# A change to a kernel

A Trainium2 kernel in Tile. Each change is traced through the code before it is run; then its result is given, and at the end why.

## The inputs

From the reference program:

~~~python
D_MODEL = 1024
BATCH = 1
SEQ = 512
DEPTH = 2
N_A = DEPTH // 2
N_B = DEPTH - N_A
N_HEADS = 16
HEAD_DIM = D_MODEL // N_HEADS
CONV_W = 3
D_FF = 2816
Q_BLOCK = 128
EPS = 1e-6
kernel_name = "yoco_shortconv_fox_hybrid"
_drawn_inputs = setup_inputs
def setup_inputs(seed: int = 0) -> dict:
    key = jax.random.key(seed)
    ks = jax.random.split(key, 17)
    f32 = jnp.float32
    out_scale = (2 * DEPTH) ** -0.5
    def nrm(k, shape, scale):
        return jax.random.normal(k, shape, f32) * scale
    def gain(k, shape):
        return 1.0 + 0.02 * jax.random.normal(k, shape, f32)
    x = nrm(ks[0], (BATCH, SEQ, D_MODEL), 1.0)
    attn_norm = gain(ks[1], (DEPTH, D_MODEL))
    ffn_norm = gain(ks[2], (DEPTH, D_MODEL))
    a_w_in = nrm(ks[3], (N_A, D_MODEL, 3 * D_MODEL), D_MODEL ** -0.5)
    a_conv = nrm(ks[4], (N_A, CONV_W, D_MODEL), CONV_W ** -0.5)
    a_w_out = nrm(ks[5], (N_A, D_MODEL, D_MODEL), out_scale * D_MODEL ** -0.5)
    kv_norm = gain(ks[6], (D_MODEL,))
    w_kvf = jnp.concatenate([
        nrm(ks[7], (D_MODEL, 2 * D_MODEL), D_MODEL ** -0.5),
        nrm(ks[8], (D_MODEL, N_HEADS), 0.1 * D_MODEL ** -0.5),
    ], axis=1)
    b_f = jax.random.uniform(ks[9], (N_HEADS,), f32, 1.0, 6.0)
    k_norm = gain(ks[10], (HEAD_DIM,))
    b_w_qg = nrm(ks[11], (N_B, D_MODEL, 2 * D_MODEL), D_MODEL ** -0.5)
    q_norm = gain(ks[12], (N_B, HEAD_DIM))
    b_w_out = nrm(ks[13], (N_B, D_MODEL, D_MODEL), out_scale * D_MODEL ** -0.5)
    ffn_w_up = nrm(ks[14], (DEPTH, D_MODEL, 2 * D_FF), D_MODEL ** -0.5)
    ffn_conv = nrm(ks[15], (DEPTH, CONV_W, D_FF), CONV_W ** -0.5)
    ffn_w_down = nrm(ks[16], (DEPTH, D_FF, D_MODEL), out_scale * D_FF ** -0.5)
    return {"x": x, "attn_norm": attn_norm, "ffn_norm": ffn_norm,
            "a_w_in": a_w_in, "a_conv": a_conv, "a_w_out": a_w_out,
            "kv_norm": kv_norm, "w_kvf": w_kvf, "b_f": b_f, "k_norm": k_norm,
            "b_w_qg": b_w_qg, "q_norm": q_norm, "b_w_out": b_w_out,
            "ffn_w_up": ffn_w_up, "ffn_conv": ffn_conv, "ffn_w_down": ffn_w_down}
def setup_inputs(seed=0):
    import zlib
    import numpy as np
    out = dict(_drawn_inputs(seed))
    spreads = {}
    factors = {'attn_norm': 3.323,
     'ffn_norm': 5.113,
     'kv_norm': 25.968,
     'k_norm': 24.21,
     'q_norm': 29.185}
    for name, (base, spread) in spreads.items():
        noise = np.random.default_rng([zlib.crc32(name.encode()), seed]).standard_normal(out[name].shape)
        drawn = base * np.exp(spread * noise) if base else spread * noise
        out[name] = __import__('jax').numpy.asarray(drawn.astype(out[name].dtype))
    for name, factor in factors.items():
        out[name] = (out[name] * factor).astype(out[name].dtype)
    return out
~~~

## The kernel

This version passes the check below. Parts that the changes do not touch are left out, as marked.

~~~python
from contextlib import ExitStack
import concourse.bass as bass
import concourse.tile as tile
from concourse import mybir
from concourse._compat import with_exitstack
F32 = mybir.dt.float32
F32R = mybir.dt.float32r
BF16 = mybir.dt.bfloat16
AF = mybir.ActivationFunctionType
ALU = mybir.AluOpType
PSUM = bass.MemoryType.PSUM
DRAM = bass.MemoryType.DRAM
P = 128
T = 512
D = 1024
KT = D // P
HT = T // 2
H = 16
NP = H // 2
HD = 64
DFF = 2816
JT = DFF // P
NB = T // P
EPS = 1e-6
PG = {"mix": 0, "ffn0": 8, "kv": 16, "attn": 24, "ffn1": 32}
PC_A = 40
PC_F = (64, 64 + 66)
PC_QN = 196
PC_KN = 197
PC_BF = 198
NPAR = 208
C_ID = 0
C_MASK = 128
C_E = 256
C_ET = 384
NCST = 384 + 1024
@with_exitstack
def trunk(ctx: ExitStack, tc: tile.TileContext, x_t, a_in, a_out, up0, down0, wk, wv, wf, wqg, b_out,
          up1, down1, par, cst, out_t):
    nc = tc.nc
    const = ctx.enter_context(tc.tile_pool(name="const", bufs=1))
    big = ctx.enter_context(tc.tile_pool(name="big", bufs=52))
    misc = ctx.enter_context(tc.tile_pool(name="misc", bufs=8))
    small = ctx.enter_context(tc.tile_pool(name="small", bufs=3))
    raws_ = ctx.enter_context(tc.tile_pool(name="raw", bufs=4))
    sums_ = ctx.enter_context(tc.tile_pool(name="sum", bufs=4))
    wide = ctx.enter_context(tc.tile_pool(name="wide", bufs=10))
    banks = {n: ctx.enter_context(tc.tile_pool(name=n, bufs=b, space=PSUM))
             for n, b in (("mm", 2), ("st", 4), ("at", 2))}
    dram = ctx.enter_context(tc.tile_pool(name="dram", bufs=1, space=DRAM))
    count = [0]
    def new(pool, tag, shape, dtype, **kw):
        count[0] += 1
        return pool.tile(shape, dtype, tag=tag, name=f"{tag}_{count[0]}", **kw)
    def G(dtype=F32):
        return new(big, "g", [P, T], dtype)
    def M(dtype=F32):
        return new(misc, "m", [P, T], dtype)
    def W(dtype=F32):
        return new(wide, "w", [P, 2 * T], dtype)
    def R():
        return new(raws_, "raw", [P, 2 * T], F32)
    def S():
        return new(sums_, "sum", [P, 2 * T], F32)
    turn = [0]
    def bank(name):
        return new(banks[name], name, [P, T], F32)
    def mmps():
        turn[0] += 1
        return bank(("mm", "mm", "st", "st", "st", "st")[turn[0] % 6])
    pr = const.tile([P, NPAR], F32, tag="pr", name="pr")
    cs = const.tile([P, C_ET], F32, tag="cs", name="cs")
    x = [G() for _ in range(KT)]
    ones = const.tile([P, P], F32R, tag="ones", name="ones")
    nc.vector.memset(ones.bitcast(F32), 1.0)
    busy = G(F32R)
    nc.vector.memset(busy.bitcast(F32), 0.0)
    idle = bank("at")
    one1 = const.tile([P, 16], F32, tag="one1", name="one1")
    nc.vector.memset(one1, 1.0)
    ident = cs[:, C_ID:C_ID + P]
    def parts(raw, n):
        hi, lo = W(F32R), W(F32R)
        nc.scalar.copy(out=hi[:, :n], in_=raw[:, :n])
        nc.vector.tensor_tensor(out=lo[:, :n], in0=raw[:, :n], in1=hi[:, :n].bitcast(F32), op=ALU.subtract)
        return [(hi[:, c:c + P], lo[:, c:c + P]) for c in range(0, n, P)]
    def weights(src, k0, k1):
        for c0 in range(k0, k1, 8):
            n = (min(k1, c0 + 8) - c0) * P
            raw = R()
            nc.sync.dma_start(out=raw[:, :n], in_=src[:, c0 * P:c0 * P + n])
            yield from parts(raw, n)
    def mac(ps, lh, rh, first, last):
        for h in range(2):
            f = slice(h * T // 2, (h + 1) * T // 2)
            go, end = first and h == 0, last and h == 1
            nc.tensor.matmul(ps[:, f], lhsT=lh[0], rhs=rh[0][:, f], start=go, stop=False, skip_group_check=True)
            nc.tensor.matmul(ps[:, f], lhsT=lh[0], rhs=rh[1][:, f], start=False, stop=False, skip_group_check=True)
            nc.tensor.matmul(ps[:, f], lhsT=lh[1], rhs=rh[0][:, f], start=False, stop=end, skip_group_check=True)
    def gemm(src, xs, k0=0):
        ps = mmps()
        nk = len(xs)
        for k, w in enumerate(weights(src, k0, k0 + nk)):
            mac(ps, w, xs[k], k == 0, k == nk - 1)
        return ps
    def gemm2(srcs, xs, hold=1, k0=0):
        pss, kept = [], []
        nk = len(xs)
        for src in srcs:
            ps = mmps()
            late = []
            for k, w in enumerate(weights(src, k0, k0 + nk)):
                if k < nk - hold:
                    mac(ps, w, xs[k], k == 0, False)
                else:
                    late.append((k, w))
            pss.append(ps)
            kept.append(late)
        for ps, late in zip(pss, kept):
            for k, w in late:
                mac(ps, w, xs[k], False, k == nk - 1)
        return pss
    def split(src, hi=None, lo=None, eng=None):
        hi = hi if hi is not None else G(F32R)
        lo = lo if lo is not None else G(F32R)
        nc.scalar.copy(out=hi, in_=src)
        (eng or nc.vector).tensor_tensor(out=lo, in0=src, in1=hi.bitcast(F32), op=ALU.subtract)
        return hi, lo
    def scaled_split(src, gain):
        hi, lo = G(F32R), G(F32R)
        chain["split"] = nc.scalar.activation(out=hi, in_=src, func=AF.Copy, scale=gain)
        chain["low"] = nc.vector.scalar_tensor_tensor(out=lo, in0=src, scalar=gain, in1=hi.bitcast(F32),
                                                      op0=ALU.mult, op1=ALU.subtract)
        return hi, lo
    chain = {}
    def ordered(ins, to):
        if to is not None:
            tc.add_manual_dep(ins.ins, to.ins.name,
                              mybir.DependencyInfo(mybir.DependencyClass.NoSync, mybir.DependencyReason.DATA),
                              reason="table set")
        return ins
    def use_exp_ln():
        ins = nc.scalar.preload_act_table_set("natural_log_exp_and_others")
        chain["set"] = ordered(ins, chain.get("silu"))
    def act_el(**kw):
        chain["exp"] = ordered(nc.scalar.activation(**kw), chain["set"])
    def act_silu(**kw):
        chain["silu"] = ordered(nc.scalar.activation(**kw), chain.get("exp"))
    def rsqrt(out, v, n, tmp):
        a, b = tmp
        act_el(out=a[:n], in_=v[:n], func=AF.Ln)
        act_el(out=a[:n], in_=a[:n], func=AF.Exp, scale=-0.5)
        nc.scalar.activation(out=b[:n], in_=a[:n], func=AF.Square)
        nc.vector.scalar_tensor_tensor(out=b[:n], in0=v[:n], scalar=-0.5, in1=b[:n], op0=ALU.mult, op1=ALU.mult)
        nc.vector.scalar_tensor_tensor(out=out[:n], in0=b[:n], scalar=1.5, in1=a[:n], op0=ALU.add, op1=ALU.mult)
    class Norm:
        def __init__(self, gain):
            self.gain = PG[gain]
            self.acc = None
            self.xs = []
        def add(self, k):
            self.split(k)
            self.square(k)
        def split(self, k):
            g = self.gain + k
            self.xs.append(scaled_split(x[k], pr[:, g:g + 1]))
        def square(self, k, eng=None):
            sq = M()
            nc.scalar.activation(out=sq, in_=x[k], func=AF.Square)
            if self.acc is not None:
                (eng or nc.gpsimd).tensor_tensor(out=sq, in0=sq, in1=self.acc, op=ALU.add)
            self.acc = sq
        def finish(self):
            ps = bank("at")
            hi, lo = split(self.acc, M(F32R), M(F32R))
            nc.tensor.matmul(ps, lhsT=ones, rhs=hi, start=True, stop=False)
            nc.tensor.matmul(ps, lhsT=ones, rhs=lo, start=False, stop=True)
            v = new(const, "v1", [P, T], F32, bufs=1)
            r = new(const, "r", [P, T], F32, bufs=1)
            nc.vector.tensor_scalar(out=v, in0=ps, scalar1=1.0 / D, scalar2=EPS, op0=ALU.mult, op1=ALU.add)
            rsqrt(r, v, P, (M(), M()))
            return r, v
    def blocks(t, n=HT):
        return t.rearrange("p (a c) -> p a c", c=n)
    def operands(f):
        t, v = S(), blocks(f)
        tv = blocks(t)
        nc.vector.tensor_tensor(out=tv[:, 0:2], in0=v[:, 0:4:3], in1=v[:, 1:2].to_broadcast([P, 2, HT]),
                                op=ALU.subtract)
        nc.vector.tensor_tensor(out=tv[:, 2], in0=tv[:, 1], in1=v[:, 0], op=ALU.add)
        nc.vector.tensor_tensor(out=tv[:, 3], in0=tv[:, 2], in1=v[:, 2], op=ALU.subtract)
        ops = {}
        for names, src in (("57", tv[:, 0:2]), ("13", v[:, 0:4:3]), ("64", tv[:, 2:4])):
            hi, lo = G(F32R), G(F32R)
            nc.scalar.copy(out=blocks(hi), in_=src)
            nc.vector.tensor_tensor(out=blocks(lo), in0=src, in1=blocks(hi).bitcast(F32), op=ALU.subtract)
            for h, n in enumerate(names):
                ops[n] = hi[:, h * HT:(h + 1) * HT], lo[:, h * HT:(h + 1) * HT]
        g = G(F32R)
        nc.scalar.copy(out=g[:, 0:HT], in_=v[:, 2])
        nc.vector.tensor_tensor(out=g[:, HT:T], in0=v[:, 2], in1=g[:, 0:HT].bitcast(F32), op=ALU.subtract)
        ops["2"] = g[:, 0:HT], g[:, HT:T]
        return ops
    class Seven:
        def __init__(self, src, n):
            self.n = n
            self.b = b = n * P
            self.raw = R(), R()
            for h, r in enumerate(self.raw):
                nc.sync.dma_start(out=r[:, 0:2 * b], in_=src[:, 2 * h * b:2 * (h + 1) * b])
        def prepare(self):
            b, (r0, r1) = self.b, self.raw
            s, s2 = S(), S()
            nc.gpsimd.tensor_tensor(out=blocks(s[:, 0:2 * b], b), in0=blocks(r0[:, 0:2 * b], b),
                                    in1=blocks(r1[:, b:2 * b], b).to_broadcast([P, 2, b]), op=ALU.add)
            nc.gpsimd.tensor_tensor(out=s2[:, 0:b], in0=s[:, 0:b], in1=r0[:, b:2 * b], op=ALU.add)
            nc.gpsimd.tensor_tensor(out=s2[:, b:2 * b], in0=s2[:, 0:b], in1=r1[:, 0:b], op=ALU.add)
            self.w = {}
            for names, raw in (("14", r0), ("2", r1), ("75", s), ("63", s2)):
                n = len(names) * b
                hi = W(F32R)
                lo = hi[:, n:2 * n] if len(names) == 1 else W(F32R)
                nc.scalar.copy(out=hi[:, 0:n], in_=raw[:, 0:n])
                nc.vector.tensor_tensor(out=lo[:, 0:n], in0=raw[:, 0:n], in1=hi[:, 0:n].bitcast(F32), op=ALU.subtract)
                for h, m in enumerate(names):
                    self.w[m] = hi[:, h * b:(h + 1) * b], lo[:, h * b:(h + 1) * b]
        def go(self, names, xs, ks):
            l, r = slice(0, HT), slice(HT, T)
            for m in names:
                ps = {"1": self.b0[:, l], "2": self.b0[:, l], "5": self.b0[:, r], "3": self.b0[:, r],
                      "7": self.b1[:, l], "4": self.b1[:, l], "6": self.b1[:, r]}[m]
                for p in ks:
                    c = slice(p * P, (p + 1) * P)
                    wh, wl = (z[:, c] for z in self.w[m])
                    xh, xl = xs[p][m]
                    nc.tensor.matmul(ps, lhsT=wh, rhs=xh, start=m in "57" and p == 0, stop=False, skip_group_check=True)
                    nc.tensor.matmul(ps, lhsT=wh, rhs=xl, start=False, stop=False, skip_group_check=True)
                    nc.tensor.matmul(ps, lhsT=wl, rhs=xh, start=False, stop=p == self.n - 1, skip_group_check=True)
        def early(self, xs, ks):
            if 0 in ks:
                self.b0, self.b1 = mmps(), mmps()
                self.s = M()
                self.v = M()
            last = self.n - 1 in ks
            for m in "5761":
                self.go(m, xs, ks)
# ... lines 247 to 255 left out
        def late(self, xs):
            self.go("342", xs, range(self.n))
    def added(sv, old, new_):
        l, r = slice(0, HT), slice(HT, T)
        (o0, o1), (x0, x1) = old, new_
        nc.gpsimd.tensor_tensor(out=o0[:, r], in0=o0[:, r], in1=sv.v[:, l], op=ALU.add)
        nc.vector.tensor_tensor(out=x1, in0=o1, in1=sv.v, op=ALU.subtract)
        nc.vector.tensor_tensor(out=x1[:, l], in0=x1[:, l], in1=sv.b1[:, l], op=ALU.subtract)
        return o0
    def conv(src, col):
        y = M()
        nc.scalar.activation(out=y, in_=src, func=AF.Copy, scale=pr[:, col + 2:col + 3])
        nc.vector.scalar_tensor_tensor(out=y[:, 1:T], in0=src[:, 0:T - 1], scalar=pr[:, col + 1:col + 2],
                                       in1=y[:, 1:T], op0=ALU.mult, op1=ALU.add)
        nc.vector.scalar_tensor_tensor(out=y[:, 2:T], in0=src[:, 0:T - 2], scalar=pr[:, col:col + 1],
                                       in1=y[:, 2:T], op0=ALU.mult, op1=ALU.add)
        return y
    def back(m, src=None):
        t = new(misc, "ld", [P, T], F32, bufs=3)
        nc.sync.dma_start(out=t, in_=(src or xsp)[m])
        return t
    def project(src, hs, norm, spilled=False, spill=False, pss=()):
        for m in range(KT):
            if m < len(pss):
# ... lines 280 to 295 left out
    class Project:
        def __init__(self, src, n):
            self.src, self.n = src, n
            self.sevens = {}
            self.load(0)
            self.load(1)
            self.sevens[0].prepare()
        def load(self, q):
            if q < KT // 2:
                self.sevens[q] = Seven(self.src[q], self.n)
        def run(self, xs, norm, last=False, hold=False, old=None):
            n = self.n
            if hold:
# ... lines 309 to 311 left out
            for q in range(KT // 2):
# ... lines 313 to 323 left out
                self.end(q, sv, norm, last, old)
        def end(self, q, sv, norm, last, src):
            l, r = slice(0, HT), slice(HT, T)
            m0, m1 = 2 * q, 2 * q + 1
# ... lines 328 to 346 left out
    def half(f, k):
        return f[:, (k % 2) * T:(k % 2 + 1) * T]
    def mixer(norm, nxt, first):
        early = {0: first}
        bu = []
        for i in range(KT):
            if i == KT - 1:
                out = Project(a_out, KT // 2)
            ph, pc, pb = early.pop(i, (None, None, None))
            if ph is None:
                ph = gemm(a_in[i, 0], norm.xs)
            if i == 0:
                early[1] = (gemm(a_in[1, 0], norm.xs), None, None)
                r, _ = norm.finish()
                r2 = M()
                nc.scalar.activation(out=r2, in_=r, func=AF.Square)
            hr = M()
            nc.vector.tensor_tensor(out=hr, in0=ph, in1=r2, op=ALU.mult)
            if pc is None:
                pc = gemm(a_in[i, 1], norm.xs)
            ch = M()
            nc.vector.tensor_tensor(out=ch, in0=pc, in1=hr, op=ALU.mult)
            u = conv(ch, PC_A + 3 * i)
            nc.gpsimd.tensor_tensor(out=u, in0=u, in1=r, op=ALU.mult)
            if pb is None:
                pb = gemm(a_in[i, 2], norm.xs)
            if i % 2 == 0:
                f = S()
            nc.vector.tensor_tensor(out=half(f, i), in0=pb, in1=u, op=ALU.mult)
            if i % 2:
                bu.append(operands(f))
        out.run(bu, nxt, hold=True, old=x_t)
    def ffn(up, down, col, norm, nxt, last=False):
        r = None
        us, parts_ = [], [6, 14, JT]
        k0 = 0
        for j in range(JT):
            if j in parts_ or j == JT - 1:
                n = min(c for c in parts_ if c >= j) // 2 - k0
                part = Project([z[:, 4 * k0 * P:4 * (k0 + n) * P] for z in down], n)
            if j == 0:
                pa, pg = gemm2((up[0, 0], up[0, 1]), norm.xs)
                r, _ = norm.finish()
            else:
                pa = gemm(up[j, 0], norm.xs)
            a = M()
            nc.vector.tensor_tensor(out=a, in0=pa, in1=r, op=ALU.mult)
            y = conv(a, col + 3 * j)
            act_silu(out=y, in_=y, func=AF.Silu)
            if j > 0:
                pg = gemm(up[j, 1], norm.xs)
            g = M()
            nc.vector.tensor_tensor(out=g, in0=pg, in1=r, op=ALU.mult)
            if j in parts_:
                part.run(us, None)
                us, k0 = [], k0 + n
            if j % 2 == 0:
                f = S()
            nc.gpsimd.tensor_tensor(out=half(f, j), in0=g, in1=y, op=ALU.mult)
            if j % 2:
                us.append(operands(f))
        part.run(us, nxt, last=last, hold=True)
    def attention(norm, nxt_norm):
        xkv = norm.xs
        use_exp_ln()
        csp = dram.tile([H, T], F32, tag="csp", name="csp")
        et = W(F32R)
        et0, et1 = et[:, 0:T], et[:, T:2 * T]
        etf = [M(), M()]
        E = const.tile([P, P], F32R, tag="E", name="E")
        identb = const.tile([P, P], BF16, tag="identb", name="identb")
        maskb = const.tile([P, P], BF16, tag="maskb", name="maskb")
        nc.vector.tensor_copy(out=E, in_=cs[:, C_E:C_E + P])
        nc.vector.tensor_copy(out=identb, in_=ident)
        nc.vector.tensor_copy(out=maskb, in_=cs[:, C_MASK:C_MASK + P])
        for q, (a, b) in enumerate(zip(etf, (et0, et1))):
            nc.sync.dma_start(out=a, in_=cst[:, C_ET + q * T:C_ET + (q + 1) * T])
            nc.vector.tensor_copy(out=b, in_=a)
        def ET(t):
            return (et0, et1)[t // 4][:, (t % 4) * P:(t % 4 + 1) * P]
        qg = const.tile([P, 16], F32, tag="qg", name="qg")[:, 0:1]
        nc.vector.tensor_scalar_mul(out=qg, in0=pr[:, PC_QN:PC_QN + 1], scalar1=HD ** -0.5)
        kg = pr[:, PC_KN:PC_KN + 1]
        wfr = M()
        nc.sync.dma_start(out=wfr[:, 0:KT * H], in_=wf)
        whl = G(F32R)[:, 0:KT * 48].rearrange("p (k c) -> p k c", c=48)
        nc.vector.memset(whl.bitcast(F32), 0.0)
        wfv = wfr[:, 0:KT * H].rearrange("p (k h) -> p k h", h=H)
        nc.vector.tensor_copy(out=whl[:, :, 0:H], in_=wfv)
        nc.vector.tensor_tensor(out=whl[:, :, 32:48], in0=wfv, in1=whl[:, :, 0:H].bitcast(F32), op=ALU.subtract)
        vs = [[] for _ in range(NB)]
        r = rt = None
        for half in range(2):
            pv = [bank(n) for n in (("mm", "mm", "st", "st"), ("st", "st", "mm", "mm"))[half]]
            for u in range(4):
                raw, hi, lo = R(), W(F32R), W(F32R)
                nc.sync.dma_start(out=raw, in_=wv[half, u])
                nc.scalar.copy(out=hi, in_=raw)
                nc.vector.tensor_tensor(out=lo, in0=raw, in1=hi.bitcast(F32), op=ALU.subtract)
                w = [(hi[:, c:c + T], lo[:, c:c + T]) for c in (0, T)]
                def step(t, k2):
                    k = 2 * u + k2
                    q = slice(t * P, (t + 1) * P)
                    mac(pv[t], (xkv[k][0][:, q], xkv[k][1][:, q]), w[k2], k == 0, k == KT - 1)
                if u < 3:
                    for k2 in range(2):
                        for t in range(NB):
                            step(t, k2)
                    if half == 0 and u == 1:
                        r, v1 = norm.finish()
                    if half == 0 and u == 2:
                        rt = const.tile([P, 16], F32, tag="rt", name="rt")[:, 0:NB]
# ... lines 459 to 462 left out
                        nc.vector.tensor_copy(out=rt, in_=tp[:, 0:NB * H].rearrange("p (i h) -> p i h", h=H)[:, :, 0])
                else:
                    for t in range(NB):
                        for k2 in range(2):
                            step(t, k2)
            for t in range(NB):
                for e in range(2):
                    v = G(F32R)
                    vs[t].append(v)
                    v = v.rearrange("p (c s d) -> p c s d", s=2, d=HD)
                    src = pv[t][:, e * 256:e * 256 + 256].rearrange("p (c d) -> p c d", d=HD)
# ... lines 474 to 481 left out
        nc.scalar.copy(out=z[:H], in_=pf[32:48])
# ... lines 483 to 498 left out
        nc.vector.tensor_tensor_scan(out=cc[:H], data0=z[:H], data1=z[:H], initial=0.0,
                                     op0=ALU.add, op1=ALU.bypass)
        nc.sync.dma_start(out=csp, in_=cc[:H])
        cq = const.tile([P, NB, H], F32, tag="cq", name="cq")
        def own_decay():
            tp = bank("st")
            for i in range(NB):
                nc.tensor.transpose(out=tp[:, i * H:(i + 1) * H], in_=cc[:H, i * P:(i + 1) * P],
                                    identity=ident[:H, :H])
            nc.vector.tensor_scalar_mul(out=cq.rearrange("p i h -> p (i h)"), in0=tp[:, 0:NB * H], scalar1=-1.0)
        waiting, jobs = [], []
        def later(n, fn):
            waiting.append([n, fn])
        def tick():
            for w in list(waiting):
                w[0] -= 1
                if w[0] <= 0:
                    waiting.remove(w)
                    w[1]()
        class Job:
            def __init__(self, src, xs, done, ks=None):
                self.src, self.xs, self.done = src, xs, done
                self.w, self.ps, self.k = None, None, 0
            def load(self):
                if self.w is None:
                    self.w = list(weights(self.src, 0, KT))
        def fill(n):
            while n > 0:
                able = [j for j in jobs[:2] if j.k < len(j.xs)]
                if able:
                    j = able[0]
                    if j.k == 0:
                        j.load()
                        j.ps = bank("mm")
                        if len(jobs) > 1 and j is jobs[0]:
                            jobs[1].load()
                    mac(j.ps, j.w[j.k], j.xs[j.k], j.k == 0, j.k == KT - 1)
                    j.k += 1
                    if j.k == KT:
                        jobs.remove(j)
                        j.done(j.ps)
                n -= 1
                tick()
        later(19, own_decay)
        ev = G()[:H]
        nc.vector.tensor_scalar_mul(out=ev, in0=v1[:H], scalar1=EPS)
        def raw_head(ps):
            raw = G()
            nc.scalar.copy(out=raw, in_=ps)
            sq = M()
            nc.scalar.activation(out=sq, in_=ps, func=AF.Square)
            return raw, split(sq, M(F32R), M(F32R), nc.gpsimd)
        def sums(pss, m, sq, first, last):
            nc.tensor.matmul(pss[:H], lhsT=E[:, m * H:(m + 1) * H], rhs=sq[0], start=first, stop=False)
            nc.tensor.matmul(pss[:H], lhsT=E[:, m * H:(m + 1) * H], rhs=sq[1], start=False, stop=last)
        ys = []
        y2 = W(F32R)
        for yy in (y2[:, 0:T], y2[:, T:2 * T], G(F32R)):
            nc.vector.memset(yy.bitcast(F32), 0.0)
            ys.append(yy)
        def roots(pss, yy):
            v, a = M(), M()
            nc.vector.scalar_tensor_tensor(out=v[:H], in0=pss[:H], scalar=1.0 / HD, in1=ev, op0=ALU.mult, op1=ALU.add)
            y = M()
            rsqrt(y, v, H, (a, M()))
            nc.vector.tensor_copy(out=yy[:H], in_=y[:H])
            nc.vector.tensor_tensor(out=yy[32:48], in0=y[:H], in1=yy[:H].bitcast(F32), op=ALU.subtract)
        def normed(raw, yy, t, gain, eng=None):
            ps = bank("st")
            nc.tensor.matmul(ps, lhsT=ET(t), rhs=yy, start=True, stop=True)
            k = M()
            nc.vector.scalar_tensor_tensor(out=k, in0=raw, scalar=gain, in1=ps, op0=ALU.mult, op1=ALU.mult)
            return split(k, eng=eng or nc.gpsimd)
        kraw, qraw, qsq, sgs = {}, {}, {}, {}
        pss = bank("at")
        def k_done(m):
            def fn(ps):
                kraw[m], sq = raw_head(ps)
                def follow():
                    sums(pss, m, sq, m == 0, m == NP - 1)
                    if m == NP - 1:
                        roots(pss, ys[2])
                later(9, follow)
            return fn
        def q_done(t):
            def fn(ps):
                qraw[t], qsq[t] = raw_head(ps)
            return fn
        def q_norm(u):
            q = bank("st")
            for t in (2 * u, 2 * u + 1):
                sums(q, t, qsq[t], t % 2 == 0, t % 2 == 1)
            roots(q, ys[u % 2])
        def g_done(t):
            def fn(ps):
                sg = G()
                nc.vector.tensor_tensor(out=sg, in0=ps, in1=r, op=ALU.mult)
                act_el(out=sg, in_=sg, func=AF.Exp, scale=-1.0)
                act_el(out=sg, in_=sg, func=AF.Ln, bias=one1[:, 0:1], scale=1.0)
                act_el(out=sg, in_=sg, func=AF.Exp, scale=-1.0)
                sgs[t] = sg
            return fn
        xq = []
        for m in range(NP):
            jobs.append(Job(wk[m], xkv, k_done(m)))
        queue = [("q", t) for t in range(4)]
        for t in range(NP):
            queue.append(("g", t))
            if t + 4 < NP:
                queue.append(("q", t + 4))
        for kind, t in queue:
            jobs.append(Job(wqg["qg".index(kind), t], xq, (q_done if kind == "q" else g_done)(t)))
        for m in range(NP):
            fill(KT)
            xq.append(scaled_split(back(m), pr[:, PG["attn"] + m:PG["attn"] + m + 1]))
        rows = (slice(0, HD), slice(HD, P))
        og = []
        class Pair:
            def __init__(self, t):
                self.t = t
                s = [W(), W()]
                self.sA, self.sB = ([z[:, 0:T], z[:, T:2 * T]] for z in s)
                self.sC = G()
                self.mx, self.bb, self.sm = (new(small, tag, [P, 4, NB], F32)[:, 0:2] for tag in ("mx", "bb", "sm"))
            def at(self, e, i):
                if i == 3:
                    return self.sA[e]
                if i == 2:
                    return self.sB[e][:, 0:384]
                if i == 0:
                    return self.sB[e][:, 384:512]
                return self.sC[:, 256 * e:256 * e + 256]
            def decay(self, q, k):
                self.q, self.k = q, k
                self.nck = []
                for e in range(2):
                    n = new(misc, "ld", [P, T], F32, bufs=3)
                    nc.sync.dma_start(out=n, in_=csp[2 * self.t + e].partition_broadcast(P))
                    self.nck.append(n)
            def scores(self, i):
                (qh, ql), (kh, kl) = self.q, self.k
                w = (i + 1) * P
                q = slice(i * P, w)
                pss = [bank("st"), bank("st")]
                for n, (lt, rt_) in enumerate(((qh, kh), (qh, kl), (ql, kh))):
                    for e in range(2):
                        nc.tensor.matmul(pss[e][:, 0:w], lhsT=lt[rows[e], q], rhs=rt_[rows[e], 0:w],
                                         start=n == 0, stop=False)
                for e in range(2):
                    nc.tensor.matmul(pss[e][:, q], lhsT=identb, rhs=maskb, start=False, stop=True)
                    nc.vector.tensor_tensor_reduce(out=self.at(e, i), in0=pss[e][:, 0:w], in1=self.nck[e][:, 0:w],
                                                   op0=ALU.add, op1=ALU.max, scale=1.0, scalar=-3.0e38,
                                                   accum_out=self.mx[:, e, i:i + 1])
            def softmax(self, i):
                cqt = cq[:, i, 2 * self.t:2 * self.t + 2]
                mx, bb, sm = (z[:, :, i] for z in (self.mx, self.bb, self.sm))
                nc.vector.tensor_tensor(out=mx, in0=mx, in1=cqt, op=ALU.add)
                nc.vector.tensor_tensor(out=bb, in0=cqt, in1=mx, op=ALU.subtract)
                for e in range(2):
                    s = self.at(e, i)
                    act_el(out=s, in_=s, func=AF.Exp, bias=bb[:, e:e + 1], scale=1.0, accum_out=sm[:, e:e + 1])
                nc.vector.reciprocal(out=sm, in_=sm)
                for e in range(2):
                    s = self.at(e, i)
                    nc.gpsimd.tensor_scalar(out=s, in0=s, scalar1=sm[:, e:e + 1], scalar2=1.0,
                                            op0=ALU.mult, op1=ALU.mult)
            def transposed(self, cols):
                ps = bank("st")
                for e, j, c0 in cols:
                    for i in range(j, NB):
                        d = c0 + (i - j) * P
                        nc.tensor.transpose(out=ps[:, d:d + P], in_=self.at(e, i)[:, j * P:(j + 1) * P],
                                            identity=ident)
                w = W(F32R)
                return split(ps, w[:, 0:T], w[:, T:2 * T])
            def pv(self, e, j, c0, hl, first=False, last=False):
                n = T - j * P
                half, c = divmod(self.t, 4)
                v = vs[j][2 * half + e][:, c * P:c * P + P]
                for q in range(2):
                    nc.tensor.matmul(self.po[e][:, j * P:T], lhsT=v, rhs=hl[q][:, c0:c0 + n],
                                     start=first and q == 0, stop=last and q == 1)
            def gate(self):
                o = M()
                for e in range(2):
                    nc.scalar.copy(out=o[rows[e]], in_=self.po[e][rows[1 - e]])
                for e in range(2):
                    nc.vector.tensor_tensor(out=o[rows[e]], in0=self.po[e][rows[e]], in1=o[rows[e]], op=ALU.add)
                nc.gpsimd.tensor_tensor(out=o, in0=o, in1=sgs[self.t], op=ALU.mult)
                gated = split(o, eng=nc.gpsimd if self.t < NP - 2 else nc.vector)
                if self.t < NP - 1:
                    later(1, lambda: og.append(gated))
                else:
                    ends.append(gated)
        kept, ends = [], []
        for m in range(2):
            jobs.append(Job(b_out[m], og, kept.append))
        def need(d, t):
            while t not in d:
                fill(1)
            return d[t]
# ... lines 700 to 708 left out
        for t in range(NP + 1):
# ... lines 710 to 745 left out
            if prev:
                prev.pv(1, 0, 0, b0, first=True)
            fill(1)
            if more:
                q_ = normed(qraw[t + 1], ys[(t + 1) // 2 % 2], t + 1, qg[:, 0:1], nc.vector)
                k_ = normed(kraw[t + 1], ys[2], t + 1, kg)
            fill(1)
            if prev:
                prev.pv(0, 2, 0, c2, last=True)
                prev.pv(1, 2, 256, c2)
            fill(1)
            if prev:
                prev.pv(1, 1, 0, b1)
                prev.pv(1, 3, 384, b1, last=True)
            fill(6)
            if prev:
                need(sgs, t - 1)
                prev.gate()
        fill(2 * KT)
        w2 = list(weights(b_out[2], 0, KT))
        ps2 = bank("st")
        for k in range(KT - 1):
            mac(ps2, w2[k], og[k], k == 0, False)
        og.append(ends[0])
        fill(2)
        mac(ps2, w2[KT - 1], og[KT - 1], False, True)
        kept.append(ps2)
        project(b_out, og, nxt_norm, spilled=True, spill=True, pss=kept)
    use_exp_ln()
    xsp = dram.tile([KT, P, T], F32, tag="xsp", name="xsp")
    for _ in range(9):
        nc.tensor.matmul(idle, lhsT=ones, rhs=busy, start=True, stop=True)
    n1 = Norm("mix")
    first = [mmps() for _ in range(3)]
    raws = [[G() for _ in range(2)] for _ in range(3)]
    def load_x(k):
        nc.sync.dma_start(out=x[k], in_=x_t[k])
    def load_w(i, c):
        nc.sync.dma_start(out=raws[i][c], in_=a_in[0, i][:, c * T:(c + 1) * T])
    nc.sync.dma_start(out=pr, in_=par)
    load_x(0)
    for i in range(3):
# ... lines 788 to 796 left out
    def split_w(i):
        rw = raws[i][len(ws[i]) // 4]
        hi, lo = split(rw)
        ws[i].extend((hi[:, c:c + P], lo[:, c:c + P]) for c in range(0, T, P))
    for k in range(KT):
        n1.split(k)
        for i in range(3):
            if k in (0, 2):
                split_w(i)
            mac(first[i], ws[i][k], n1.xs[k], k == 0, k == KT - 1)
    n2 = Norm("ffn0")
    with tc.issue_after(chain["split"].ins), tc.issue_after(chain["low"].ins):
        for k in range(KT):
            n1.square(k, nc.vector)
            x[k] = None
        mixer(n1, n2, first)
    n3 = Norm("kv")
    ffn(up0, down0, PC_F[0], n2, n3)
    n4 = Norm("ffn1")
    attention(n3, n4)
    ffn(up1, down1, PC_F[1], n4, None, last=True)
def kernel(**inputs):
    import numpy as np
    import concourse.bacc as _bacc
    from concourse.bass_utils import run_bass_kernel_spmd as _run
    f = np.float32
    inp = {k: np.asarray(v) for k, v in inputs.items()}
    def tiles(w):
        k, m = w.shape
        return w.reshape(k // P, P, m // P, P).transpose(2, 1, 0, 3).reshape(m // P, P, k)
    def pairs(w, cuts):
        t = tiles(w)
        t = t.reshape(t.shape[0] // 2, 2, P, -1, 2, P)
        a = [t[:, i, :, c0:c1, e].reshape(t.shape[0], P, -1)
             for c0, c1 in zip(cuts[:-1], cuts[1:]) for i, e in ((0, 0), (1, 1), (0, 1), (1, 0))]
        return np.concatenate(a, axis=2)
    def columns(v):
        return v.reshape(-1, P).T
# ... lines 835 to 849 left out
    arrays["b_out"] = tiles(inp["b_w_out"][0])
# ... lines 851 to 873 left out
    args = [nc.dram_tensor(k, arrays[k].shape, F32, kind="ExternalInput").ap() for k in order]
    args.append(nc.dram_tensor("out_t", (KT, P, T), F32, kind="ExternalOutput").ap())
# ... lines 876 to 881 left out
~~~

## The check

Each version is built for the chip and then run in the instruction-level simulator with its race detector on. The run must end, and the outputs must be finite and agree with the reference within bounds. A version can fail by a data race, a semaphore race, a deadlock, NaN or inf, wrong values, a read of memory that it has not written, or a refusal by the build. The simulator fills memory that was never written with NaN and refuses most reads of bytes that still belong to an earlier tile. Tile gives a tile its slot at its first write; tiles of one tag take their slots in the order in which the code first writes them, while other ready work may be reordered; a deadlock over slots is found when the kernel is built.

## Change 1, to the kernel above

~~~diff
--- before.py
+++ after.py
@@ -39,29 +39,35 @@
           up1, down1, par, cst, out_t):
     nc = tc.nc
     const = ctx.enter_context(tc.tile_pool(name="const", bufs=1))
-    big = ctx.enter_context(tc.tile_pool(name="big", bufs=52))
     misc = ctx.enter_context(tc.tile_pool(name="misc", bufs=8))
     small = ctx.enter_context(tc.tile_pool(name="small", bufs=3))
-    raws_ = ctx.enter_context(tc.tile_pool(name="raw", bufs=4))
-    sums_ = ctx.enter_context(tc.tile_pool(name="sum", bufs=4))
-    wide = ctx.enter_context(tc.tile_pool(name="wide", bufs=10))
+    normed_ = ctx.enter_context(tc.tile_pool(name="norm", bufs=16))
     banks = {n: ctx.enter_context(tc.tile_pool(name=n, bufs=b, space=PSUM))
              for n, b in (("mm", 2), ("st", 4), ("at", 2))}
     dram = ctx.enter_context(tc.tile_pool(name="dram", bufs=1, space=DRAM))
+    pool = {}
+    def stage(*sizes):
+        pools = ExitStack()
+        pool.clear()
+        for name, bufs in sizes:
+            pool[name] = pools.enter_context(tc.tile_pool(name=name, bufs=bufs))
+        return pools
     count = [0]
     def new(pool, tag, shape, dtype, **kw):
         count[0] += 1
         return pool.tile(shape, dtype, tag=tag, name=f"{tag}_{count[0]}", **kw)
     def G(dtype=F32):
-        return new(big, "g", [P, T], dtype)
+        return new(pool["g"], "g", [P, T], dtype)
     def M(dtype=F32):
         return new(misc, "m", [P, T], dtype)
+    def N():
+        return new(normed_, "n", [P, T], F32R)
     def W(dtype=F32):
-        return new(wide, "w", [P, 2 * T], dtype)
+        return new(pool["w"], "w", [P, 2 * T], dtype)
     def R():
-        return new(raws_, "raw", [P, 2 * T], F32)
+        return new(pool["raw"], "raw", [P, 2 * T], F32)
     def S():
-        return new(sums_, "sum", [P, 2 * T], F32)
+        return new(pool["sum"], "sum", [P, 2 * T], F32)
     turn = [0]
     def bank(name):
         return new(banks[name], name, [P, T], F32)
@@ -70,6 +76,8 @@
         return bank(("mm", "mm", "st", "st", "st", "st")[turn[0] % 6])
     pr = const.tile([P, NPAR], F32, tag="pr", name="pr")
     cs = const.tile([P, C_ET], F32, tag="cs", name="cs")
+    dense = (("raw", 4), ("sum", 4), ("g", 32), ("w", 12))
+    pools = stage(*dense)
     x = [G() for _ in range(KT)]
     ones = const.tile([P, P], F32R, tag="ones", name="ones")
     nc.vector.memset(ones.bitcast(F32), 1.0)
@@ -80,16 +88,21 @@
     nc.vector.memset(one1, 1.0)
     ident = cs[:, C_ID:C_ID + P]
     def parts(raw, n):
-        hi, lo = W(F32R), W(F32R)
-        nc.scalar.copy(out=hi[:, :n], in_=raw[:, :n])
-        nc.vector.tensor_tensor(out=lo[:, :n], in0=raw[:, :n], in1=hi[:, :n].bitcast(F32), op=ALU.subtract)
-        return [(hi[:, c:c + P], lo[:, c:c + P]) for c in range(0, n, P)]
-    def weights(src, k0, k1):
-        for c0 in range(k0, k1, 8):
-            n = (min(k1, c0 + 8) - c0) * P
-            raw = R()
-            nc.sync.dma_start(out=raw[:, :n], in_=src[:, c0 * P:c0 * P + n])
-            yield from parts(raw, n)
+        step = 2 * T if "w" in pool else T
+        for c0 in range(0, n, step):
+            c1 = min(n, c0 + step)
+            if step > T:
+                hi, lo = W(F32R), W(F32R)
+            else:
+                hi, lo = new(pool["whi"], "whi", [P, T], F32R), new(pool["wlo"], "wlo", [P, T], F32R)
+            w = c1 - c0
+            nc.scalar.copy(out=hi[:, :w], in_=raw[:, c0:c1])
+            nc.vector.tensor_tensor(out=lo[:, :w], in0=raw[:, c0:c1], in1=hi[:, :w].bitcast(F32), op=ALU.subtract)
+            yield from ((hi[:, c:c + P], lo[:, c:c + P]) for c in range(0, w, P))
+    def weights(src):
+        raw = R()
+        nc.sync.dma_start(out=raw, in_=src)
+        yield from parts(raw, D)
     def mac(ps, lh, rh, first, last):
         for h in range(2):
             f = slice(h * T // 2, (h + 1) * T // 2)
@@ -97,20 +110,18 @@
             nc.tensor.matmul(ps[:, f], lhsT=lh[0], rhs=rh[0][:, f], start=go, stop=False, skip_group_check=True)
             nc.tensor.matmul(ps[:, f], lhsT=lh[0], rhs=rh[1][:, f], start=False, stop=False, skip_group_check=True)
             nc.tensor.matmul(ps[:, f], lhsT=lh[1], rhs=rh[0][:, f], start=False, stop=end, skip_group_check=True)
-    def gemm(src, xs, k0=0):
+    def gemm(src, xs):
         ps = mmps()
-        nk = len(xs)
-        for k, w in enumerate(weights(src, k0, k0 + nk)):
-            mac(ps, w, xs[k], k == 0, k == nk - 1)
+        for k, w in enumerate(weights(src)):
+            mac(ps, w, xs[k], k == 0, k == KT - 1)
         return ps
-    def gemm2(srcs, xs, hold=1, k0=0):
+    def gemm2(srcs, xs, hold=1):
         pss, kept = [], []
-        nk = len(xs)
         for src in srcs:
             ps = mmps()
             late = []
-            for k, w in enumerate(weights(src, k0, k0 + nk)):
-                if k < nk - hold:
+            for k, w in enumerate(weights(src)):
+                if k < KT - hold:
                     mac(ps, w, xs[k], k == 0, False)
                 else:
                     late.append((k, w))
@@ -118,7 +129,7 @@
             kept.append(late)
         for ps, late in zip(pss, kept):
             for k, w in late:
-                mac(ps, w, xs[k], False, k == nk - 1)
+                mac(ps, w, xs[k], False, k == KT - 1)
         return pss
     def split(src, hi=None, lo=None, eng=None):
         hi = hi if hi is not None else G(F32R)
@@ -126,8 +137,8 @@
         nc.scalar.copy(out=hi, in_=src)
         (eng or nc.vector).tensor_tensor(out=lo, in0=src, in1=hi.bitcast(F32), op=ALU.subtract)
         return hi, lo
-    def scaled_split(src, gain):
-        hi, lo = G(F32R), G(F32R)
+    def scaled_split(src, gain, at=None):
+        hi, lo = at or (G(F32R), G(F32R))
         chain["split"] = nc.scalar.activation(out=hi, in_=src, func=AF.Copy, scale=gain)
         chain["low"] = nc.vector.scalar_tensor_tensor(out=lo, in0=src, scalar=gain, in1=hi.bitcast(F32),
                                                       op0=ALU.mult, op1=ALU.subtract)
@@ -163,7 +174,7 @@
             self.square(k)
         def split(self, k):
             g = self.gain + k
-            self.xs.append(scaled_split(x[k], pr[:, g:g + 1]))
+            self.xs.append(scaled_split(x[k], pr[:, g:g + 1], (N(), N())))
         def square(self, k, eng=None):
             sq = M()
             nc.scalar.activation(out=sq, in_=x[k], func=AF.Square)
@@ -216,7 +227,7 @@
             nc.gpsimd.tensor_tensor(out=s2[:, 0:b], in0=s[:, 0:b], in1=r0[:, b:2 * b], op=ALU.add)
             nc.gpsimd.tensor_tensor(out=s2[:, b:2 * b], in0=s2[:, 0:b], in1=r1[:, 0:b], op=ALU.add)
             self.w = {}
-            for names, raw in (("14", r0), ("2", r1), ("75", s), ("63", s2)):
+            for names, raw in (("75", s), ("14", r0), ("63", s2), ("2", r1)):
                 n = len(names) * b
                 hi = W(F32R)
                 lo = hi[:, n:2 * n] if len(names) == 1 else W(F32R)
@@ -410,8 +421,8 @@
         xkv = norm.xs
         use_exp_ln()
         csp = dram.tile([H, T], F32, tag="csp", name="csp")
-        et = W(F32R)
-        et0, et1 = et[:, 0:T], et[:, T:2 * T]
+        et0 = G(F32R)
+        et1 = G(F32R)
         etf = [M(), M()]
         E = const.tile([P, P], F32R, tag="E", name="E")
         identb = const.tile([P, P], BF16, tag="identb", name="identb")
@@ -439,11 +450,15 @@
         for half in range(2):
             pv = [bank(n) for n in (("mm", "mm", "st", "st"), ("st", "st", "mm", "mm"))[half]]
             for u in range(4):
-                raw, hi, lo = R(), W(F32R), W(F32R)
+                raw = R()
                 nc.sync.dma_start(out=raw, in_=wv[half, u])
-                nc.scalar.copy(out=hi, in_=raw)
-                nc.vector.tensor_tensor(out=lo, in0=raw, in1=hi.bitcast(F32), op=ALU.subtract)
-                w = [(hi[:, c:c + T], lo[:, c:c + T]) for c in (0, T)]
+                w = []
+                for c in (0, T):
+                    hi = new(pool["whi"], "whi", [P, T], F32R)
+                    lo = new(pool["wlo"], "wlo", [P, T], F32R)
+                    nc.scalar.copy(out=hi, in_=raw[:, c:c + T])
+                    nc.vector.tensor_tensor(out=lo, in0=raw[:, c:c + T], in1=hi.bitcast(F32), op=ALU.subtract)
+                    w.append((hi, lo))
                 def step(t, k2):
                     k = 2 * u + k2
                     q = slice(t * P, (t + 1) * P)
@@ -521,7 +536,7 @@
                 self.w, self.ps, self.k = None, None, 0
             def load(self):
                 if self.w is None:
-                    self.w = list(weights(self.src, 0, KT))
+                    self.w = list(weights(self.src))
         def fill(n):
             while n > 0:
                 able = [j for j in jobs[:2] if j.k < len(j.xs)]
@@ -542,8 +557,8 @@
         later(19, own_decay)
         ev = G()[:H]
         nc.vector.tensor_scalar_mul(out=ev, in0=v1[:H], scalar1=EPS)
-        def raw_head(ps):
-            raw = G()
+        def raw_head(ps, at=None):
+            raw = at or G()
             nc.scalar.copy(out=raw, in_=ps)
             sq = M()
             nc.scalar.activation(out=sq, in_=ps, func=AF.Square)
@@ -552,8 +567,8 @@
             nc.tensor.matmul(pss[:H], lhsT=E[:, m * H:(m + 1) * H], rhs=sq[0], start=first, stop=False)
             nc.tensor.matmul(pss[:H], lhsT=E[:, m * H:(m + 1) * H], rhs=sq[1], start=False, stop=last)
         ys = []
-        y2 = W(F32R)
-        for yy in (y2[:, 0:T], y2[:, T:2 * T], G(F32R)):
+        for _ in range(3):
+            yy = G(F32R)
             nc.vector.memset(yy.bitcast(F32), 0.0)
             ys.append(yy)
         def roots(pss, yy):
@@ -582,7 +597,7 @@
             return fn
         def q_done(t):
             def fn(ps):
-                qraw[t], qsq[t] = raw_head(ps)
+                qraw[t], qsq[t] = raw_head(ps, N().bitcast(F32))
             return fn
         def q_norm(u):
             q = bank("st")
@@ -610,15 +625,15 @@
             jobs.append(Job(wqg["qg".index(kind), t], xq, (q_done if kind == "q" else g_done)(t)))
         for m in range(NP):
             fill(KT)
-            xq.append(scaled_split(back(m), pr[:, PG["attn"] + m:PG["attn"] + m + 1]))
+            xq.append(scaled_split(back(m), pr[:, PG["attn"] + m:PG["attn"] + m + 1], (N(), N()) if m > 2 else None))
         rows = (slice(0, HD), slice(HD, P))
         og = []
         class Pair:
             def __init__(self, t):
                 self.t = t
-                s = [W(), W()]
-                self.sA, self.sB = ([z[:, 0:T], z[:, T:2 * T]] for z in s)
-                self.sC = G()
+                self.sA = [new(pool["s"], "s", [P, T], F32) for _ in range(2)]
+                self.sB = [new(pool["s"], "s", [P, T], F32) for _ in range(2)]
+                self.sC = new(pool["s"], "s", [P, T], F32)
                 self.mx, self.bb, self.sm = (new(small, tag, [P, 4, NB], F32)[:, 0:2] for tag in ("mx", "bb", "sm"))
             def at(self, e, i):
                 if i == 3:
@@ -669,8 +684,7 @@
                         d = c0 + (i - j) * P
                         nc.tensor.transpose(out=ps[:, d:d + P], in_=self.at(e, i)[:, j * P:(j + 1) * P],
                                             identity=ident)
-                w = W(F32R)
-                return split(ps, w[:, 0:T], w[:, T:2 * T])
+                return split(ps, new(pool["pt"], "pt", [P, T], F32R), new(pool["pt"], "pt", [P, T], F32R))
             def pv(self, e, j, c0, hl, first=False, last=False):
                 n = T - j * P
                 half, c = divmod(self.t, 4)
@@ -762,7 +776,7 @@
                 need(sgs, t - 1)
                 prev.gate()
         fill(2 * KT)
-        w2 = list(weights(b_out[2], 0, KT))
+        w2 = list(weights(b_out[2]))
         ps2 = bank("st")
         for k in range(KT - 1):
             mac(ps2, w2[k], og[k], k == 0, False)
@@ -812,9 +826,12 @@
         mixer(n1, n2, first)
     n3 = Norm("kv")
     ffn(up0, down0, PC_F[0], n2, n3)
+    pools.close()
     n4 = Norm("ffn1")
-    attention(n3, n4)
-    ffn(up1, down1, PC_F[1], n4, None, last=True)
+    with stage(("raw", 3), ("whi", 4), ("wlo", 4), ("g", 42), ("pt", 6), ("s", 10)):
+        attention(n3, n4)
+    with stage(*dense):
+        ffn(up1, down1, PC_F[1], n4, None, last=True)
 def kernel(**inputs):
     import numpy as np
     import concourse.bacc as _bacc
~~~

### Trace

1. The hunks, in order.
   - Pools: `big`, `raw`, `sum` and `wide` become staged pools, and `norm` (tag "n", 16 slots) is new.
   - The dense stage has raw 4, sum 4, g 32 and w 12.
   - `parts`, `weights`, `gemm` and `gemm2`: lazy, and in 512-column halves (tags "whi", "wlo") where no "w" pool exists.
   - `scaled_split`, `Norm.split`: outputs go to tag "n".
   - `Seven.prepare`: order becomes 75, 14, 63, 2.
   - Attention: `et0`, `et1` and `ys` move to "g", and `wv` splits to whi/wlo.
   - `qraw` and `xq[3..7]` move to "n", scores to "s", transposed probabilities to "pt".
   - End: `pools.close()`, an attention stage, then a second dense stage.

2. Space, in bytes per partition.
   - const: 832+1536+512+64+2048+2048+512+256+256+64+64+256 = 8448.
   - misc is 11*2048 = 22528, small 9*64 = 576, norm 16*2048 = 32768. The base is 64320.
   - Dense: 16384+16384+65536+49152 = 147456.
   - Attention: 12288+8192+8192+86016+12288+20480 = 147456.
   - Either stage gives 211776. The Trainium skill gives 224 KiB less 16 KiB, which is 212992. The old pools also sum to 211776. It fits with about 1,200 bytes left.

3. Are the pools closed in stack order? Dense is entered after const, misc, small, norm, the banks and dram, and `pools.close()` comes before the next `stage`. `pool.clear()` drops stale names. The values that cross the boundary are `n3.xs` and `n4.xs` (norm pool), `xsp` (DRAM) and const tiles. The `x` tiles are in the closed pool, but attention reads the residual through `back(m)`, from `xsp`. The writing of `xsp` sits in left-out lines. Nothing printed reads a closed pool.

4. Do 32 "g" slots serve the start? x is 8, `busy` 1, `raws` 6, and `split_w` makes 2 tiles for each of 6 raw halves, 12. That is 27. In the mixer `operands` makes 3*2+1 = 7 per pair and 4 pairs make 28, while the early tiles are last read by code traced before. Four slots remain for whatever `end` takes; its lines are left out.

5. In `ffn` the parts have 3, 4 and 4 pairs: 21, 28 and 28 tiles. At j = 6 `part.run(us, None)` is coded before the first operands of the next part, so a waiting operand waits only on earlier code. Nothing in that run needs the later operand. No cycle is visible there.

6. "w" in the dense stages: one `prepare` takes 2+2+2+1 = 7, and a `gemm` takes 2. The count rises from 10 to 12. The reordering in `prepare` keeps names and halves paired: "75" with `s`, "14" with `r0`, "63" with `s2`, "2" with `r1`. `s` and `s2` are still written before. Values do not move.

7. Laziness of `parts`: could a matmul read a half before its split? The generator emits the copy and the subtraction before it yields slices. For step 512, n = 1024 gives c0 = 0 and 512, four slices each, so k = 0..7 in order. `w = c1 - c0` is 512. `raw` is filled entirely by `nc.sync.dma_start(out=raw, in_=src)`, and the `src` tile rows are D = 1024 wide. This closes for every printed caller. `project` is partly left out.

8. "whi" has 4 slots. Two loaded jobs hold 2 each, 4 in all; the load of a third comes after `jobs.remove(j)`. The tight place is `w2 = list(weights(b_out[2]))`. The two `b_out` jobs may lack k = 7, since the last `og` entry is still in `ends`. Their first halves, k = 0..3, have had their last reader, so each holds one slot. Two plus two is 4, and the load fits. "wlo" counts the same.

9. "n" has 16 slots. `n1` takes 16; `n2` and `n3` refill them only after the readers of the preceding norm. In attention `xq[3]` is written in code before k jobs 4 to 7, while all 16 slots hold `xkv`. Does job 4 need `xq[3]`? It reads `xkv`, and its weights and `kraw` use other tags, so the write waits and the jobs go on. `back(3..5)` fill the three "ld" slots and `back(6)` waits too; no k job uses that tag. Job 7 releases the slots.

10. Then 10 tiles of `xq` and 6 of `qraw` make 16. `qraw[6]` needs a release, which the `normed` reading `qraw[0]` gives; `qraw[7]` needs that of `qraw[1]`. Those reads depend on q jobs 0 and 1 and on `kraw`, not on q job 6. The bank of q job 6 is "mm", and `normed` uses "st". No cycle follows. `n4` comes at the end, when these have been read.

11. "g" with 42 slots in attention.
    - Lasting: `et0/et1` 2, `vs` 16, `ev` 1, `ys` 3, which is 22. Add `kraw` 8 and `xq[0..2]` 6: 36.
    - In the pair loop, up to t = 3, after `normed` for t+1: 22 + xq 6 + kraw (6-t) + 4 for q and k + 2t gated + live `sgs`, so 38+t plus `sgs`.
    - At t = 3 this is 41 plus `sgs`, so it passes 42 if more than one `sgs` tile is then live; by the end of t = 4 pair 3's `pv` has released eight `vs` tiles.

12. Is that pace possible? The old code held in "g" at the same point 18 + one `sC` + 16 of `xq` + (6-t) + 4 + 2t + `sgs` + live `qraw` a, that is the new count plus 7+a, against 52. The new limit is 10 lower, so the margin is no smaller only with a at least 3. The queue keeps q jobs ahead of g jobs, so a of 2 is plausible up to t = 3, which makes the margin smaller by 1. After `xq` ends, at t = 6, with eight `vs` tiles released: 14+4+12+2 = 32; at t = 7, even counting unreleased q and k, 34. The fill counts of the loop's first part are left out, so this is close but not refuted.

13. "s": five tiles per pair, two pairs live, 10. `sB` is written in columns 0:384 and 384:512 and `sC` in two halves, each region before the exponential reads it. "pt": two per `transposed`, three live. A fourth waits for the `pv` of the first, which does not depend on it. Part of that order is left out.

14. Operands: `N().bitcast(F32)` is written by ScalarE from PSUM as fp32 and read by VectorE as fp32 in `normed`, one PSUM input and one SBUF input. `at or G()` has the same form as `(src or xsp)`. The GpSimd instructions touched use SBUF only. All are legal.

15. Forecast: no printed line shows a fault. The riskiest new access is the write of `xq[3]` into a full "n" pool, closed by k jobs 4 to 7 reading nothing of it. Next is the "g" count of 42, which rests on the job pace. A slot deadlock is the leading alternative; passing is expected.

Verdict before the run: it passes the check (chance of passing: 80 in 100).

### Result

The version passed the check.

## Why change 1 passed

A near version deadlocked:

~~~text
DeadlockException: Deadlock detected!
Tile ld_1179_8278 (needed by I-8279, InstDMACopy from kernel.py::649) is waiting for a slot of tag 'ld' of pool 'misc' (bufs=3); all of that tag's slots are held by ld_1091_7855, ld_1104_7930, ld_1178_8276.
[cut]
~~~

From that version to this one:

~~~diff
--- before.py
+++ after.py
@@ -61,4 +61,6 @@
     def M(dtype=F32):
         return new(misc, "m", [P, T], dtype)
+    def N():
+        return new(normed_, "n", [P, T], F32R)
     def W(dtype=F32):
         return new(pool["w"], "w", [P, 2 * T], dtype)
@@ -173,5 +175,5 @@
         def split(self, k):
             g = self.gain + k
-            self.xs.append(scaled_split(x[k], pr[:, g:g + 1], [new(normed_, "n", [P, T], F32R) for _ in range(2)]))
+            self.xs.append(scaled_split(x[k], pr[:, g:g + 1], (N(), N())))
         def square(self, k, eng=None):
             sq = M()
@@ -556,6 +558,6 @@
         ev = G()[:H]
         nc.vector.tensor_scalar_mul(out=ev, in0=v1[:H], scalar1=EPS)
-        def raw_head(ps):
-            raw = G()
+        def raw_head(ps, at=None):
+            raw = at or G()
             nc.scalar.copy(out=raw, in_=ps)
             sq = M()
@@ -596,5 +598,5 @@
         def q_done(t):
             def fn(ps):
-                qraw[t], qsq[t] = raw_head(ps)
+                qraw[t], qsq[t] = raw_head(ps, N().bitcast(F32))
             return fn
         def q_norm(u):
@@ -624,5 +626,5 @@
         for m in range(NP):
             fill(KT)
-            xq.append(scaled_split(back(m), pr[:, PG["attn"] + m:PG["attn"] + m + 1]))
+            xq.append(scaled_split(back(m), pr[:, PG["attn"] + m:PG["attn"] + m + 1], (N(), N()) if m > 2 else None))
         rows = (slice(0, HD), slice(HD, P))
         og = []
~~~

The place that separates this version from the near one is tag "g" while the attention inputs are formed. Lasting "g" tiles are 2 for `et0`/`et1`, 16 in `vs`, `ev` and 3 in `ys`: 22. The k jobs add 8 `kraw`. All of `xq` there would add 16, making 46 against 42.

The line that prevents this is `(N(), N()) if m > 2 else None`: ten `xq` tiles go to "n", six stay in "g", and the sum is 36. `raw_head(ps, N().bitcast(F32))` moves `qraw` out too.

The near version lacked both. In code order 22 + 7 `kraw` + 12 tiles of `xq[0..5]` is 41; the high half of `xq[6]` is the 42nd and its low half finds no slot. So `back(6)` and `back(7)` keep their "ld" slots. The q jobs need all of `xq`. `kraw` is freed only by `normed`, and where its calls are printed the one for k follows the one for the same head's q, which comes first in tag "m" and needs `qraw`. The message's held `ld_1091` and `ld_1104` are likely these two: the printed code makes exactly 12 other tiles between them. `ld_1178` and the waiting `ld_1179` are likely the `decay` pair.

The rule, from the check and the message, is that a tile needs a free slot at first write. The original kernel had 52 slots, with `et` and two `ys` in `wide`: 18 + 8 + 16 = 42.

On a chip. No chip run of this version is shown, and a pass in the simulator leaves that open.

The trace in hindsight. The forecast was right. Steps 9 and 11 decided it: `xq[3]` can wait for "n" because k jobs 4 to 7 do not need it, and `kraw` with six `xq` tiles brings "g" to 36. The trace never counted the 46 that the move avoids.

Step 3 is false in "The values that cross the boundary are `n3.xs` and `n4.xs` (norm pool), `xsp` (DRAM) and const tiles": `acc`, made by `M()` in `misc`, crosses too, since `finish` reads it in the next stage. `misc` stays open.

Steps 3, 4, 10, 12 and 13 rested partly on left-out lines or job pace. The run settles the open "g" doubt of step 12 and the "s" and "pt" counts of step 13.

To carry over. When a slot pool is shrunk and its tiles are moved between tags, add up the tiles that must be live together before the first reader that can free any, here `xq` and `kraw` before the q jobs, and compare the sum with the new slot count.
